# A change to a kernel

A Trainium2 kernel in raw Bass. Each change is traced through the code before it is run; then its result is given, and at the end why.

## The inputs

From the reference program:

~~~python
D_MODEL = 1024
BATCH = 1
SEQ = 256
DEPTH = 1
MEM_LEN = 256
HEAD_DIM = 64
MIX_WIDTH = D_MODEL
DA_WIDTH = MIX_WIDTH // 2
SB_WIDTH = MIX_WIDTH - DA_WIDTH
DA_HEADS = DA_WIDTH // (2 * HEAD_DIM)
DA_V = 2 * HEAD_DIM
SB_HEADS = SB_WIDTH // HEAD_DIM
DA_Q_COLS = DA_HEADS * 2 * HEAD_DIM
DA_K_COLS = DA_HEADS * 2 * HEAD_DIM
DA_V_COLS = DA_HEADS * DA_V
SB_COLS = SB_HEADS * HEAD_DIM
IN_COLS = DA_Q_COLS + DA_K_COLS + DA_V_COLS + 3 * SB_COLS
ROT_DIM = HEAD_DIM // 4
ROPE_THETA = 500000.0
X_HEADS = 4
X_HEAD_DIM = D_MODEL // X_HEADS
D_FF = 4 * D_MODEL
Q_BLOCK = 128
EPS = 1e-6
ROPE_THETA_2 = 10000.0
NORM_EPS = 1e-6
NEG = -1e30
NSA_HEADS = 12
NSA_KV_GROUPS = 3
NSA_HPG = NSA_HEADS // NSA_KV_GROUPS
CMP_BLOCK = 32
CMP_STRIDE = 16
CMP_HIDDEN = 256
SLC_BLOCK = 64
SLC_TOPK = 16
WIN_SIZE = 512
SLC_Q_BLOCK = 64
WIN_Q_BLOCK = 128
DIL_PAIRS = ((128, 1), (512, 4), (2048, 16))
DIL_GROUPS = len(DIL_PAIRS)
DIL_HPG = 4
DIL_HEADS = DIL_GROUPS * DIL_HPG
def setup_inputs(seed=0):
    out = dict(first_inputs(seed))
    for name, value in second_inputs(seed + 1).items():
        if name != "x":
            out[name + "_2"] = value
    return out
def setup_inputs(seed=0):
    import zlib
    import numpy as np
    out = dict(_drawn_inputs(seed))
    spreads = {}
    factors = {'lambda_k1': 3.127,
     'lambda_q2': 3.306,
     'g_subln': 4.834,
     'g_cross': 8.0,
     'g_mem': 8.0,
     'g_mlp': 3.211,
     'norm1_g_2': 7.557,
     'q_norm_a_2': 8.0,
     'k_norm_cmp_2': 8.0,
     'k_norm_slc_2': 8.0,
     'k_norm_win_2': 8.0,
     'cmp_k_pos_2': 5.913,
     'q_norm_b_2': 8.0,
     'k_norm_b_2': 8.0,
     'norm2_g_2': 8.825,
     'cmp_v_pos_2': 6.064}
    for name, (base, spread) in spreads.items():
        noise = np.random.default_rng([zlib.crc32(name.encode()), seed]).standard_normal(out[name].shape)
        drawn = base * np.exp(spread * noise) if base else spread * noise
        out[name] = __import__('jax').numpy.asarray(drawn.astype(out[name].dtype))
    for name, factor in factors.items():
        out[name] = (out[name] * factor).astype(out[name].dtype)
    return out
~~~

## The kernel

This version passes the check below. Parts that the changes do not touch are left out, as marked.

~~~python
import math
from contextlib import ExitStack
import numpy as np
import concourse.bass as bass
from concourse import mybir
D = 1024
S = 256
P = 128
NT = S // P
KT = D // P
HD = 64
EPS = 1e-6
NEG = -1e30
FF = 4 * D
CMP_N = (S - 32) // 16 + 1
DIL = ((128, 1), (512, 4), (2048, 16))
QA, KC, VC, KS, VS, KW, VW, GA, QB, KB, VB, GM = (
# ... lines 18 to 20 left out
C_ID, C_TRI, C_ONE = 0, 128, 256
C_CS2, C_SN2 = 384, 448
C_CMA, C_CMM = 512, 542
C_KCC, C_KCS = 572, 604
C_INV = 636
C_SMALL = 644
C_CAUS, C_STR, C_DIL = 644, 772, 900
C_ALL = C_DIL + 3 * 384
def constants():
# ... lines 30 to 49 left out
    for g, (win, dil) in enumerate(DIL):
        for t in range(NT):
            d = (t * P + i)[:, None] - np.arange((t + 1) * P)[None, :]
            ok = (d >= 0) & (d % dil == 0) & (d <= win)
            at = C_DIL + 384 * g + P * t
            c[:, at:at + P * (t + 1)] = np.where(ok, 0.0, NEG)
    return c
def build(nc, a, out):
    f32, f32r, bf16, i32 = (mybir.dt.float32, mybir.dt.float32r, mybir.dt.bfloat16, mybir.dt.int32)
    ALU, ACT, AX = mybir.AluOpType, mybir.ActivationFunctionType, mybir.AxisListType
    ctx = ExitStack()
    with ctx:
        def sb(name, shape, dt=f32):
            return ctx.enter_context(nc.sbuf_tensor(name, shape, dt))
        def sem(name):
            return ctx.enter_context(nc.semaphore(name))
        RAW = [sb(f"raw{i}", [P, 2048]) for i in range(3)]
# ... lines 67 to 72 left out
        gbuf = [sb(f"gain{i}", [P, D]) for i in range(2)]
        cst = sb("cst", [P, C_SMALL])
        mbf = sb("mbf", [P, P + C_ALL - C_SMALL], bf16)
        AR = sb("arena", [P, 16712])
        ST = sb("small", [P, 1710])
        posi = sb("posi", [P, NT], i32)
        PS = ctx.enter_context(nc.psum_tensor("ps", [P, 4096], f32))
        st_at = [0]
        def small(n):
            st_at[0] += n
            assert st_at[0] <= 1710, st_at[0]
            return ST[:, st_at[0] - n:st_at[0]]
        def bank(b, n=1):
            return PS[:, 512 * b:512 * (b + n)]
        ident = cst[:, C_ID:C_ID + P]
# ... lines 88 to 98 left out
        pr1 = [AR[:, 12288 + 512 * i:12800 + 512 * i] for i in range(4)]
        sbz = [AR[:, 0:768], AR[:, 14336:15104]]
        sba = [AR[:, 768:1536], AR[:, 15104:15872]]
        comb1 = AR[:, 15872:16384]
        sq1 = AR[:, 12288:13312]
        qxT = AR[:, 0:2048]
        u2 = AR[:, 0:2 * GM].rearrange("p (t c) -> p t c", t=NT)
        qT = AR[:, 8520:10056]
# ... lines 107 to 116 stand in the diff
        pr2 = [AR[:, 14664 + 512 * i:15176 + 512 * i] for i in range(4)]
        ta = AR[:, 14664:16200]
        act_q = AR[:, 14664:15688]
        comb2 = gbuf[1][:, 0:256]
        g45 = AR[:, 8520:9544]
        sq_junk = AR[:, 14664:15688]
        sqb = xn[:, :, :].rearrange("p t c -> p (t c)")[:, 0:1536]
        eps = small(1)
        marks = small(40)
# ... lines 126 to 135 left out
        lame = small(2)
        nlam = small(1)
        gsub = small(128)
        ss_s, y0_s, rs_s = small(8), small(8), small(8)
        posf = small(2)
        ang = small(32)
        rn = small(32)
        scs = small(32)
        rp = AR[:, 14336:14848]
# ... lines 145 to 151 stand in the diff
        smax = small(24)
        cden = small(24)
# ... lines 154 to 165 stand in the diff
        msk_loaded, misc_loaded = sem("msk_loaded"), sem("misc_loaded")
        gain_loaded = [sem(f"gain_loaded{i}") for i in range(7)]
        out_stored = sem("out_stored")
        hi_done = sem("hi_done")
# ... lines 170 to 175 left out
        tb_done = sem("tb_done")
        tb_hi = sem("tb_hi")
        tb_evac = sem("tb_evac")
# ... lines 179 to 194 left out
        sub_sq, sub_y0 = sem("sub_sq"), sem("sub_y0")
        z_done, z_ln = sem("z_done"), sem("z_ln")
        z_sp, z_cum, z_at, z_pv = sem("z_sp"), sem("z_cum"), sem("z_at"), sem("z_pv")
        up_evac = sem("up_evac")
# ... lines 199 to 208 stand in the diff
        dl_weights, dl_mixed = sem("dl_weights"), sem("dl_mixed")
        pool_step = sem("pool_step")
        bank_done = sem("bank_done")
        diag_ready = sem("diag_ready")
# ... lines 213 to 252 left out
        IN2 = len(strips)
# ... lines 254 to 373 left out
        def scores_of(n):
            half = bank(4 - 2 * (n % 2), 2).rearrange("p (r x) -> p r x", r=2)[:, :, 0:256]
# ... lines 376 to 387 left out
        def _(sp):
            sp.dma_start(h[:, :, :], a["x"].rearrange("o (t p) d -> p (o t) d", p=P)).then_inc(x_loaded, 16)
            sp.dma_start(gbuf[0][:, :], gain_src(0)).then_inc(gain_loaded[0], 16)
            sp.dma_start(cst[:, :], a["cst"][:, 0:C_SMALL]).then_inc(cst_loaded, 16)
# ... lines 392 to 404 left out
            for n, (src, size, s) in enumerate(halves):
# ... lines 406 to 433 left out
                if n == 4:
                    sp.dma_start(AR[:, 0:C_ALL - C_SMALL], a["cst"][:, C_SMALL:C_ALL]).then_inc(msk_loaded, 16)
# ... lines 436 to 444 left out
        def _(pool):
            for s in range(NS):
                if s == IN2 + 13:
                    pool.wait_ge(dl_weights, 1)
                    for t in range(NT):
# ... lines 450 to 454 left out
                        G.tensor_tensor(u2[:, t, 512:768], u2[:, t, 512:768], u2[:, t, 768:1024],
                                        ALU.add).then_inc(pool_step, 1)
                        pool.wait_ge(pool_step, 2 * t + 2)
                        G.tensor_tensor(xn[:, t, 768:1024], u2[:, t, 512:768], u2[:, t, 1024:1280],
                                        ALU.add).then_inc(dl_mixed, 1)
# ... lines 460 to 473 left out
        def _(act):
            chain = [0]
            def link(ins):
                chain[0] += 1
                ins.then_inc(act_step, 1)
                act.wait_ge(act_step, chain[0])
            def norm_stats(i, src):
# ... lines 481 to 488 left out
                nc.scalar.activation(y0_n[:, c], nr_n[:, c], ACT.Exp, scale=-0.5).then_inc(norm_sq, 1)
            strip_n = [0]
            def hi(s, part=None):
                assert s == strip_n[0]
                strip_n[0] += part != 0
                if s >= 2 and part != 1:
                    act.wait_ge(strip_done, s - 1)
                for q, n in enumerate(half_of[s]):
                    if part is not None and q != part:
                        continue
                    raw_wait(act, n)
                    for c0, c1 in pieces(q, halves[n][1]):
                        nc.scalar.activation(HI[s % 2][:, 2048 * q + c0:2048 * q + c1], RAW[n % 3][:, c0:c1],
                                             ACT.Copy).then_inc(hi_done, 1)
            tb = [0]
            fill = [0]
            def fill_hi():
                buf, done = FILLS[fill[0]]
                act.wait_ge(strip_done, done)
                for b in range(4):
                    t, kh = b // 2, b % 2
                    act.wait_ge(tb_done, tb[0] + 1)
# ... lines 511 to 540 left out
            act.wait_ge(tb_done, 4)
# ... lines 542 to 546 left out
            nc.scalar.activation(lame, lams, ACT.Exp).then_inc(lam_exp, 1)
# ... lines 548 to 557 left out
            for half in range(2):
# ... lines 559 to 570 left out
                if half == 0:
                    act.wait_ge(sub_sq, 1)
                    link(nc.scalar.activation(y0_s, ss_s, ACT.Ln, scale=1.0 / P, bias=eps))
                    nc.scalar.activation(y0_s, y0_s, ACT.Exp, scale=-0.5).then_inc(sub_y0, 1)
                    hi(9, 1)
                for j in (2 * half, 2 * half + 1):
# ... lines 577 to 579 left out
                    nc.scalar.activation(wide(sba[j % 2]), z_bank(j), ACT.Exp).then_inc(z_at, 1)
# ... lines 581 to 615 left out
            def head_stats(i, col, heads):
# ... lines 617 to 619 left out
                nc.scalar.activation(v, u2[:, :, col:col + 64 * heads], ACT.Square).then_inc(hn_sq, 1)
                act.wait_ge(hn_ss, i + 1)
                m = 2 * heads
                link(nc.scalar.activation(y0_h[:, 0:m], ss_h[:, 0:m], ACT.Ln, scale=1.0 / HD, bias=eps))
                nc.scalar.activation(y0_h[:, 0:m], y0_h[:, 0:m], ACT.Exp, scale=-0.5).then_inc(hn_y0, 1)
            hi(IN2 + 3)
            act.wait_ge(evac_done, strips[IN2 + 1]["evac"])
            head_stats(0, QA, 12)
            hi(IN2 + 4)
            hi(IN2 + 5)
            act.wait_ge(evac_done, strips[IN2 + 3]["evac"])
# ... lines 631 to 641 stand in the diff
            act.wait_ge(evac_done, strips[IN2 + 5]["evac"])
            head_stats(3, QB, 12)
            hi(IN2 + 8)
# ... lines 645 to 653 stand in the diff
                if n - U_A in (1, 2):
                    hi(IN2 + 12, n - U_A - 1)
                if n - U_A in (14, 15):
                    hi(IN2 + 13, n - U_A - 14)
# ... lines 658 to 660 left out
                if n == U_N + 4:
                    act.wait_ge(dl_arg, 1)
                    nc.scalar.activation(dl[1], dl[1], ACT.Exp).then_inc(dl_exp, 1)
# ... lines 664 to 667 left out
            for c, w in ((QB, 1536), (QA, 512)):
                nc.scalar.activation(u2[:, :, c:c + w], u2[:, :, c:c + w], ACT.Sigmoid).then_inc(gates_sig, 1)
# ... lines 670 to 679 left out
        def _(dve):
# ... lines 681 to 684 left out
            def link(ins):
                chain[0] += 1
                ins.then_inc(dve_step, 1)
                dve.wait_ge(dve_step, chain[0])
            def signal(sm, n):
                cell = marks[:, marked[0]:marked[0] + 1]
                marked[0] += 1
                assert marked[0] <= marks.shape[1]
                V.tensor_copy(cell, eps).then_inc(sm, n)
            def newton(r, ss, y0, width):
                n = ss.shape[1]
                p = ss.shape[0]
                m, q = t_nr1[0:p, 0:n], t_nr2[0:p, 0:n]
                V.tensor_scalar(m, ss, 1.0 / width, EPS, ALU.mult, ALU.add).then_inc(dve_step, 1)
                chain[0] += 1
                link(V.scalar_tensor_tensor(q, y0, -0.5, y0, ALU.mult, ALU.mult))
                link(V.tensor_tensor(q, q, m, ALU.mult))
                link(V.scalar_tensor_tensor(r, q, 1.5, y0, ALU.add, ALU.mult))
            def bc(ap, shape):
                return ap.broadcast_to(shape)
# ... lines 705 to 718 left out
            def fill_lo():
                buf, done = FILLS[fill[0]]
                dve.wait_ge(strip_done, done)
                for b in range(4):
# ... lines 723 to 728 left out
                    V.tensor_tensor(dst, src, sub, ALU.subtract).then_inc(tb_evac, 1)
                    tb[0] += 1
                fill[0] += 1
            def tb_take(fn, last=None):
                dve.wait_ge(tb_done, tb[0] + 1)
                fn(bank(4 + tb[0] % 4)).then_inc(tb_evac, 1)
                tb[0] += 1
                dve.wait_ge(tb_evac, tb[0])
            def evac(s, dst, scale=None, rows=None, rb=False):
# ... lines 738 to 742 left out
                if rows is not None:
                    V.tensor_tensor(dst, src, bc(rows.unsqueeze(2), [P, NT, d["w"]]), ALU.mult).then_inc(evac_done, 1)
                elif rb:
                    V.scalar_tensor_tensor(dst.rearrange("p (c u) -> p c u", u=S),
                                           src.rearrange("p (c u) -> p c u", u=S), scale,
                                           bc(rB.unsqueeze(1), [P, 4, S]), ALU.mult, ALU.mult).then_inc(evac_done, 1)
                elif scale is None:
                    V.tensor_copy(dst, src).then_inc(evac_done, 1)
                else:
                    V.tensor_scalar(dst, src, scale, None, ALU.mult).then_inc(evac_done, 1)
# ... lines 753 to 777 left out
            def broadcast_rstd(i, dst):
# ... lines 779 to 784 left out
                V.tensor_scalar(rB, dst[:, 0:S], -1.0, None, ALU.mult).then_inc(rb_taken, 1)
# ... lines 786 to 790 left out
            for b in range(4):
                t, c = b // 2, slice(512 * (b % 2), 512 * (b % 2) + 512)
                V.tensor_tensor(xn[:, t, c], h[:, t, c], gbuf[0][:, c], ALU.mult).then_inc(xn_ready, 1)
            signal(norm_used, 1)
            fill_lo()
            for n_hi, raw, c0, c1 in ((2, 0, 1024, 2048), (3, 1, 2048, 4096)):
                dve.wait_ge(hi_done, n_hi)
                V.tensor_tensor(LO[0][:, c0:c1], RAW[raw][:, c0 - 2048 * raw:c1 - 2048 * raw],
                                HI[0][:, c0:c1].bitcast(f32), ALU.subtract).then_inc(lo_first, 1)
            dve.wait_ge(msk_loaded, 16)
            V.tensor_copy(mbf[:, P:], AR[:, 0:C_ALL - C_SMALL]).then_inc(masks_ready, 1)
            V.tensor_copy(identb, ident).then_inc(masks_ready, 1)
# ... lines 803 to 824 left out
            V.tensor_reduce(lams, lamp.rearrange("p (a c) -> p a c", a=2), AX.X, ALU.add).then_inc(lam_arg, 1)
            def rope1(u):
# ... lines 827 to 830 left out
                sn = bc(sc[:, 0].unsqueeze(2), [P, NT, 8, 8])
# ... lines 832 to 837 left out
                V.tensor_tensor(x2, tmp[2], tmp[3], ALU.add).then_inc(qk_ready, 1)
# ... lines 839 to 852 left out
            def unit_loop(n0, n1, post, hook):
                for i in range(n0, n1 + 2):
                    if i < n1:
                        u = units[i]
                        dve.wait_ge(sc_done, i + 1)
                        V.tensor_reduce(den_of(i)[1], scores_of(i), AX.X, ALU.max, negate=True).then_inc(mx_done, 1)
                    if n0 <= i - 1 < n1:
# ... lines 860 to 862 left out
                        V.tensor_copy(units[i - 1]["pr"][2 + (i - 1) % 2], bank(6)).then_inc(pt_done, 1)
# ... lines 864 to 867 left out
            def post_diff(n, u):
# ... lines 869 to 874 left out
                V.tensor_tensor(w.rearrange("p (s c) -> p s c", c=P), o,
                                bc(coef[:, 0:k].unsqueeze(2), [P, k, P]), ALU.mult).then_inc(post_done, 1)
# ... lines 877 to 885 left out
            dve.wait_ge(tb_done, 8)
# ... lines 887 to 891 left out
            def sub_norm():
                ya = xn[:, :, 0:512]
                link(V.tensor_tensor(sq1.rearrange("p (t c) -> p t c", t=NT), ya, ya, ALU.mult))
                V.tensor_reduce(ss_s, sq1.rearrange("p (s c) -> p s c", c=P), AX.X, ALU.add).then_inc(sub_sq, 1)
# ... lines 896 to 901 left out
            for half in range(2):
                for j in (2 * half, 2 * half + 1):
                    dve.wait_ge(z_ln, j + 1)
                    V.scalar_tensor_tensor(wide(sbz[j % 2]), z_bank(j), 0.0, wide(sbz[j % 2]),
                                           ALU.max, ALU.add).then_inc(z_sp, 1)
# ... lines 907 to 910 left out
            for t in range(NT):
                V.tensor_copy(xn[:, t, 512:1024], bank(2 + t)).then_inc(xn_ready, 2)
# ... lines 913 to 920 left out
            def post_cross(n, u):
                k = 2
                link(V.reciprocal(coef[:, 0:k].rearrange("p (r s) -> p r s", r=2), den_of(n)[0]))
                o = bank(7).rearrange("p (s c) -> p s c", c=256)
                y = xn[:, u["t"], 256 * u["hs"][0]:256 * u["hs"][0] + 512].rearrange("p (s c) -> p s c", c=256)
                V.tensor_tensor(y, o, bc(coef[:, 0:k].unsqueeze(2), [P, k, 256]), ALU.mult).then_inc(post_done, 1)
                dve.wait_ge(post_done, n + 1)
# ... lines 928 to 933 stand in the diff
            row_scale(3)
            broadcast_rstd(3, bank(0))
            def activate(j, done, a0, abuf, i=None):
                def at(count, per_turn):
                    return count if i is None else i * per_turn + count
                dve.wait_ge(strip_done, at(done, 4))
                V.scalar_tensor_tensor(act_q.rearrange("p (c u) -> p c u", u=S),
                                       bank(4 + 2 * (j % 2), 2).rearrange("p (c u) -> p c u", u=S), 0.0,
                                       bc(rB.unsqueeze(1), [P, 4, S]), ALU.max, ALU.mult).then_inc(up_evac, 1)
                n = a0 + j + 1
                dve.wait_ge(up_evac, at(n, 2))
                V.tensor_tensor(act_q, act_q, act_q, ALU.mult).then_inc(sq_ready, 1)
                dve.wait_ge(sq_ready, at(n, 2))
                dve.wait_ge(a_hi, at(n, 2))
                c = slice(1024 * (j % 2), 1024 * (j % 2) + 1024)
                V.tensor_tensor(XL[abuf][:, c], act_q, XH[abuf][:, c].bitcast(f32), ALU.subtract).then_inc(a_lo, 1)
                dve.wait_ge(a_lo, at(n, 2))
# ... lines 951 to 973 left out
            def head_norm(i, col, heads, gain, outs):
# ... lines 975 to 989 left out
                V.tensor_reduce(ss_h[:, 0:2 * heads], sqb[:, 0:n].rearrange("p (s c) -> p s c", c=HD),
                                AX.X, ALU.add).then_inc(hn_ss, 1)
# ... lines 992 to 1002 left out
                signal(hn_done, 1)
            def u2_evac(c):
                evac(IN2 + c, u2[:, :, 512 * c:512 * c + strips[IN2 + c]["w"]], rows=r45)
            def dup_views(buf):
                v = buf.rearrange("p (t g d c) -> p t g d c", t=NT, g=3, d=2)
                return [v[:, :, :, 0, :], v[:, :, :, 1, :]]
            u2_evac(0)
            u2_evac(1)
# ... lines 1011 to 1096 stand in the diff
            dve.wait_ge(tb_done, tb[0] + 1)
            src = bank(4 + tb[0] % 4)[:, 0:48].rearrange("p (g c) -> p g c", g=3)[:, :, 0:15]
            kb = kcB.rearrange("p (g z c) -> p g z c", g=3, z=2)
            link(V.tensor_copy(kb[0:64, :, 0, 0:15], src[0:64]))
            V.tensor_copy(kb[64:128, :, 1, 0:15], src[64:128]).then_inc(tb_evac, 1)
            tb[0] += 1
            dve.wait_ge(tb_evac, tb[0])
# ... lines 1104 to 1112 stand in the diff
            cmm = cst[:, C_CMM:C_CMM + 30].rearrange("p (t c) -> p t c", t=NT)
            tb_take(lambda src: V.tensor_tensor(
                s4, src[:, 0:384].rearrange("p (t m c) -> p t m c", t=NT, m=12)[:, :, :, 0:15],
                bc(cma.unsqueeze(2), [P, NT, 12, CMP_N]), ALU.add))
            link(V.tensor_reduce(smax, s3, AX.X, ALU.max))
            V.tensor_tensor(s3, s3, bc(smax.unsqueeze(2), [P, 24, CMP_N]), ALU.subtract).then_inc(cs_arg, 1)
            link(V.memset(pc, 0.0))
            dve.wait_ge(cs_exp, 1)
            link(V.tensor_reduce(cden, s3, AX.X, ALU.add))
# ... lines 1122 to 1126 left out
            V.tensor_tensor(pc.rearrange("p (s c) -> p s c", c=32)[:, :, 0:15], s3,
                            bc(cden.unsqueeze(2), [P, 24, CMP_N]), ALU.mult).then_inc(pc_ready, 1)
# ... lines 1129 to 1132 left out
            for b in range(3):
# ... lines 1134 to 1136 left out
                else:
                    dve.wait_ge(tb_done, tb[0] + 1)
                    src = bank(4 + tb[0] % 4)
                    link(V.tensor_copy(xn[:, t, c:768], src[:, 0:768 - c]))
                    V.tensor_copy(xn[:, t + 1, 0:c + 512 - 768], src[:, 768 - c:512]).then_inc(tb_evac, 1)
                    tb[0] += 1
                    dve.wait_ge(tb_evac, tb[0])
# ... lines 1144 to 1147 left out
            def post_nsa(n, u):
# ... lines 1149 to 1155 left out
                V.tensor_tensor(w.rearrange("p (s c) -> p s c", c=64),
                                bank(7)[:, 0:64 * k].rearrange("p (s c) -> p s c", c=64),
                                bc(coef[:, 0:k].unsqueeze(2), [P, k, 64]), ALU.mult).then_inc(post_done, 1)
# ... lines 1159 to 1163 left out
            def post_dil(n, u):
                k = len(u["segs"])
                c = 512 + 64 * u["hs"][0]
                V.tensor_copy(u2[:, u["t"], c:c + 64 * k].rearrange("p (s r c) -> p r s c", r=2, c=64),
                              bank(7)[:, 0:64 * k].rearrange("p (r s c) -> p r s c", r=2, c=64)).then_inc(post_done, 1)
            gate_cols = [QB, QB + 512, QB + 1024, QA]
            def gate_evac(g):
# ... lines 1171 to 1173 left out
                V.tensor_tensor(u2[:, :, gate_cols[g]:gate_cols[g] + 512], src,
                                bc(r45.unsqueeze(2), [P, NT, 512]), ALU.mult).then_inc(evac_done, 1)
# ... lines 1176 to 1183 left out
            def dilation_max():
# ... lines 1185 to 1187 left out
                V.tensor_tensor(lse, lse, bc(d8v[0].unsqueeze(2), [P, NT, 3, 4]), ALU.subtract).then_inc(dl_arg, 1)
# ... lines 1189 to 1213 left out
            for b in range(4):
# ... lines 1215 to 1220 left out
                V.tensor_tensor(xn[:, t, c], xn[:, t, c], gb, ALU.add).then_inc(xn_ready, 1)
# ... lines 1222 to 1230 left out
        def _(pe):
            T = nc.tensor
# ... lines 1233 to 1242 left out
            def three(dst, xh, xl, wh, wl, start, stop, w_stationary):
                pairs = [(xh, wh), (xh, wl), (xl, wh)] if not w_stationary else [(xh, wh), (xl, wh), (xh, wl)]
# ... lines 1245 to 1253 left out
            def strip(s, first=0, last=None, fill_waits={}, i=None):
                def at(count, per_turn):
# ... lines 1256 to 1262 left out
                if first == 0:
                    pe.wait_ge(lo_done, at(los(half_of[s][0]), 8))
                    if m == "up":
                        if d["j"] >= 2 or ups[0] >= 8:
                            pe.wait_ge(up_evac, at(ups[0] - 1, 2))
# ... lines 1268 to 1270 left out
                    if m == "down":
                        a_n[0] += 1
                        pe.wait_ge(a_lo, at(a_n[0], 2))
                b0 = 4 + 2 * (d["j"] % 2) if m == "up" else d.get("pair", 0)
                for n_step, (o, k) in enumerate(steps[first:last]):
                    if n_step in fill_waits:
                        pe.wait_ge(tb_evac, fill_waits[n_step])
                    if s == 0 and first + n_step == 0:
                        pe.wait_ge(lo_first, 1)
                    if first + n_step == (2 if m in ("acc", "down", "mixed") else 4):
                        pe.wait_ge(lo_done, at(los(half_of[s][1]), 8))
# ... lines 1282 to 1308 left out
            def tb_bank():
                n = tb[0]
                if n >= 4:
                    pe.wait_ge(tb_evac, n - 3)
                tb[0] += 1
                return bank(4 + n % 4)
            def fill(k, posts={}):
                for b in range(4):
# ... lines 1317 to 1324 left out
                    last.then_inc(tb_done, 1)
                fills[0] += 1
            def broadcast_rstd(dst):
                bcasts[0] += 1
                pe.wait_ge(diag_ready, 2 * bcasts[0])
                T.matmul(dst[:, 0:S], negones, diag, start=True, stop=True).then_inc(rb_done, 1)
            def head_T(src, n_pairs):
                for b in range(n_pairs // 2):
                    dst = tb_bank()
                    for q in range(4):
                        pair, t = 2 * b + q // 2, q % 2
                        last = T.transpose(dst[:, P * q:P * q + P], src(pair, t), ident)
                    last.then_inc(tb_done, 1)
# ... lines 1338 to 1381 left out
            def row_strips(s):
                strip(s, fill_waits={0: tb[0] - 3, 8: tb[0] - 1})
                pe.wait_ge(tb_evac, tb[0])
# ... lines 1385 to 1399 left out
            strip(0, fill_waits={0: tb[0] - 2, 8: tb[0]})
# ... lines 1401 to 1412 left out
            pe.wait_ge(tb_evac, tb[0])
# ... lines 1414 to 1472 left out
            pe.wait_ge(tb_evac, tb[0])
# ... lines 1474 to 1481 left out
            pe.wait_ge(tb_evac, tb[0])
# ... lines 1483 to 1485 left out
            strip(IN2, fill_waits={0: tb[0] - 2, 8: tb[0]})
            for c in range(1, 4):
                strip(IN2 + c)
            dst = tb_bank()
# ... lines 1490 to 1497 stand in the diff
            pe.wait_ge(at_ready, 2)
            dst = tb_bank()
            pe.wait_ge(w1_loaded, 16 * len(W1_PARTS))
            raw_wait(pe, RAW_W1)
            w1 = [[RAW[RAW_W1 % 3][:, 256 * k:256 * k + 256] for k in range(8)], []]
            for place, name, _, nk in W1_PARTS:
# ... lines 1504 to 1519 stand in the diff
            dst = tb_bank()
            for kv in range(2):
                for g in range(3):
# ... lines 1523 to 1542 stand in the diff
                    c = 16 * (12 * t + 2 * pair)
                    last = T.matmul(dst[:, c:c + 32], qT[:, 256 * pair + P * t:256 * pair + P * t + P],
# ... lines 1545 to 1557 stand in the diff
                for q in (2 * b, 2 * b + 1):
                    last = T.matmul(dst[:, 256 * (q % 2):256 * (q % 2) + 256], pcT[:, P * q:P * q + P],
                                    vcB[:, 256 * (q % 3):256 * (q % 3) + 256], start=True, stop=True)
# ... lines 1561 to 1567 stand in the diff
            def hook2(i):
                k = i - U_A
                if k == 0:
                    pe.wait_ge(evac_done, strips[IN2 + 10]["evac"])
                if k < 13:
                    strip(IN2 + 11, 16 * k // 13, 16 * (k + 1) // 13)
                elif 14 <= k < 28:
                    strip(IN2 + 12, 16 * (k - 14) // 14, 16 * (k - 13) // 14)
# ... lines 1576 to 1582 left out
            pe.wait_ge(tb_evac, tb[0])
            mlp_products(MLP2, NS)
def _pieces():
    rest, out = 2 * math.pi, []
    for bits in (8, 9, 9):
        e = math.floor(math.log2(rest))
        q = 2.0 ** (e - bits + 1)
        p = math.floor(rest / q) * q
        out.append(p)
        rest -= p
# ... lines 1593 to 1599 stand in the diff
        "cmp_k_pos_2", "cmp_k_w1_2", "cmp_k_w2_2", "cmp_v_pos_2", "cmp_v_w1_2", "cmp_v_w2_2",
        "q_norm_b_2", "k_norm_b_2", "w_o_a_2", "w_o_b_2", "w_out_2", "norm2_g_2", "w_up_2", "w_down_2"]
def kernel(**inputs):
    import numpy as _np
# ... lines 1604 to 1608 left out
    for name in _INS:
        v = _np.ascontiguousarray(inputs[name])
        arrays[f"in_{name}"] = v
        aps[name] = nc.dram_tensor(f"in_{name}", v.shape, _mybir.dt.from_np(v.dtype), kind="ExternalInput").ap()
    arrays["in_cst"] = constants()
    aps["cst"] = nc.dram_tensor("in_cst", arrays["in_cst"].shape, _mybir.dt.float32, kind="ExternalInput").ap()
# ... lines 1615 to 1618 left out
~~~

## The check

Each version is built for the chip and then run in the instruction-level simulator with its race detector on. The run must end, and the outputs must be finite and agree with the reference within bounds. A version can fail by a data race, a semaphore race, a deadlock, NaN or inf, wrong values, a read of memory that it has not written, or a refusal by the build. The simulator fills memory that was never written with NaN and refuses most reads of bytes that still belong to an earlier tile.

## Change 1, to the kernel above

~~~diff
--- before.py
+++ after.py
@@ -107,10 +107,9 @@
         kT = AR[:, 10056:11592]
         qbT = AR[:, 11592:13128]
         kbT = AR[:, 13128:14664]
-        kdup = [AR[:, 11592:12360], AR[:, 12360:13128]]
-        cdup = AR[:, 13128:14664]
-        kc2 = AR[:, 11592:13128]
-        AT = AR[:, 13128:14568]
+        kcx = AR[:, 11592:13896]
+        kc2 = kcx[:, 256:1792]
+        kdup = [AR[:, 13896:14664], AR[:, 15048:15816]]
         vcB = AR[:, 13128:13896]
         pc = AR[:, 11592:12360]
         pcT = AR[:, 12360:13128]
@@ -145,7 +144,7 @@
         gq = small(6 * 64)
         T1, T2 = gbuf[1][:, 256:384], gbuf[1][:, 384:512]
         ss_h, y0_h, rs_h = small(24), small(24), small(24)
-        pe2 = small(32)
+        posh = small(4)
         vecs = small(128)
         w2sb = sb("w2sb", [P, 2, 2, 64])
         sgn = small(72)
@@ -154,12 +153,13 @@
         dl = [small(24) for _ in range(4)]
         d8 = [small(8) for _ in range(3)]
         cwork = gbuf[0][:, :]
-        hx, hu, hg = cwork[:, 0:180], cwork[:, 180:360], cwork[:, 360:540]
-        kcn = cwork[0:15, 0:192]
-        kcd = cwork[0:15, 192:576]
+        hx, hu = cwork[:, 0:192], cwork[:, 192:384]
+        kva, ksq = cwork[0:15, 0:192], cwork[0:15, 192:384]
+        kcd = gbuf[1][0:15, 512:896]
+        kcT1, kcT2 = cwork[0:15, 672:736], cwork[0:15, 736:800]
+        kvb = cwork[0:15, 800:992]
         kcB = cwork[:, 576:672]
         hrow = cwork[:, 768:1024]
-        ktmp = cwork[:, 816:1008]
         scb = gbuf[1][:, 512:872]
         raw_loaded = [sem(f"raw_loaded{i}") for i in range(3)]
         x_loaded, mem_loaded, cst_loaded = sem("x_loaded"), sem("mem_loaded"), sem("cst_loaded")
@@ -199,10 +199,10 @@
         sq_ready = sem("sq_ready")
         a_hi, a_lo = sem("a_hi"), sem("a_lo")
         hn_sq, hn_ss, hn_y0, hn_done = sem("hn_sq"), sem("hn_ss"), sem("hn_y0"), sem("hn_done")
-        at_ready, ge_arg, ge_exp, hid_ready = (sem("at_ready"), sem("ge_arg"), sem("ge_exp"),
+        at_ready, ge_arg, ge_sig, hid_ready = (sem("at_ready"), sem("ge_arg"), sem("ge_sig"),
                                                sem("hid_ready"))
-        kc_ss, kc_y0, kc_ready = sem("kc_ss"), sem("kc_y0"), sem("kc_ready")
-        sg_arg, sg_exp = sem("sg_arg"), sem("sg_exp")
+        kc_sq, kc_ss, kc_y0, kc_ready = sem("kc_sq"), sem("kc_ss"), sem("kc_y0"), sem("kc_ready")
+        sg_sig = sem("sg_sig")
         cs_arg, cs_exp, pc_ready = sem("cs_arg"), sem("cs_exp"), sem("pc_ready")
         dl_den, dl_ln, dl_arg, dl_exp = sem("dl_den"), sem("dl_ln"), sem("dl_arg"), sem("dl_exp")
         gates_in, gates_sig = sem("gates_in"), sem("gates_sig")
@@ -631,11 +631,14 @@
             head_stats(1, KS, 3)
             head_stats(2, KW, 3)
             hi(IN2 + 6)
-            act.wait_ge(sg_arg, 1)
-            nc.scalar.activation(sgn, sgn, ACT.Exp, scale=-1.0).then_inc(sg_exp, 1)
+            nc.scalar.activation(sgn.rearrange("p (t c) -> p t c", t=NT), u2[:, :, GA:GA + 36],
+                                 ACT.Sigmoid).then_inc(sg_sig, 1)
             act.wait_ge(ge_arg, 1)
-            nc.scalar.activation(hu, hu, ACT.Exp).then_inc(ge_exp, 1)
+            nc.scalar.activation(hu, hu, ACT.Sigmoid, scale=2.0 * math.sqrt(2.0 / math.pi)).then_inc(ge_sig, 1)
             hi(IN2 + 7)
+            act.wait_ge(tb_done, TB_W2)
+            act.wait_ge(hid_ready, 1)
+            nc.scalar.activation(ksq, bank(4 + (TB_W2 - 1) % 4)[0:15, 0:192], ACT.Square).then_inc(kc_sq, 1)
             act.wait_ge(kc_ss, 1)
             link(nc.scalar.activation(y0_h[0:15, 0:3], ss_h[0:15, 0:3], ACT.Ln, scale=1.0 / HD, bias=eps[0:15, :]))
             nc.scalar.activation(y0_h[0:15, 0:3], y0_h[0:15, 0:3], ACT.Exp, scale=-0.5).then_inc(kc_y0, 1)
@@ -645,9 +648,9 @@
             act.wait_ge(evac_done, strips[IN2 + 6]["evac"])
             head_stats(4, KB, 12)
             hi(IN2 + 9)
+            hi(IN2 + 10)
             act.wait_ge(cs_arg, 1)
             nc.scalar.activation(scb[:, :], scb[:, :], ACT.Exp).then_inc(cs_exp, 1)
-            hi(IN2 + 10)
             hi(IN2 + 11)
             for n in range(U_A, NU):
                 exps(n)
@@ -928,6 +931,8 @@
                 signal(xn_ready, 1)
             unit_loop(U_X, U_A, post_cross, lambda i: None)
             fill_lo()
+            V.memset(kcx[:, 0:256], 0.0)
+            V.memset(kcx[:, 1792:2304], 0.0)
             residual(15, gbuf[1])
             signal(norm_used, 1)
             fill_lo()
@@ -1011,86 +1016,84 @@
             x = u2[:, :, QA:QA + 768].rearrange("p t (m c) -> p t m c", c=HD)
             head_norm(0, QA, 12, 0, [x])
             u2_evac(2)
-            for kv, col in ((0, KC), (1, VC)):
-                for o in dup_views(cdup[:, 768 * kv:768 * kv + 768]):
-                    link(V.tensor_copy(o, u2[:, :, col:col + 192].rearrange("p t (g c) -> p t g c", g=3)))
             signal(at_ready, 1)
             u2_evac(3)
-            gv = sgn.rearrange("p (t c) -> p t c", t=NT)
-            V.tensor_scalar(gv, u2[:, :, GA:GA + 36], -80.0, None, ALU.max).then_inc(sg_arg, 1)
-            tb_take(lambda src: V.tensor_copy(pe2, src[:, 0:32]))
-            for b in range(3):
+            pos = [kcx[:, c:c + 32].rearrange("p (y z) -> p y z", z=2)[:, :, 0] for c in (0, 1792)]
+            dve.wait_ge(tb_done, tb[0] + 1)
+            src = bank(4 + tb[0] % 4)
+            V.tensor_copy(pos[0], src[:, 0:16])
+            V.tensor_copy(pos[1], src[:, 16:32]).then_inc(tb_evac, 1)
+            tb[0] += 1
+            for p0, n in ((0, 2), (2, 1)):
                 dve.wait_ge(tb_done, tb[0] + 1)
-                src = bank(4 + tb[0] % 4)
-                link(V.tensor_copy(kc2[0:64, 512 * b:512 * b + 512], src[0:64, :]))
-                V.tensor_copy(kc2[64:128, 512 * b:512 * b + 512].rearrange("p (g u) -> p g u", u=S)[:, :, 0:S - 1],
-                              src[64:128, :].rearrange("p (g u) -> p g u", u=S)[:, :, 1:S]).then_inc(tb_evac, 1)
+                src = bank(4 + tb[0] % 4)[:, 0:S * n].rearrange("p (i u) -> p i u", u=S)
+                dst = kc2[:, 512 * p0:512 * p0 + 512 * n].rearrange("p (i x u) -> p i x u", x=2, u=S)
+                for x in range(2):
+                    rows = src[64 * x:64 * x + 64]
+                    V.tensor_copy(dst[0:64, :, x, :], rows)
+                    last = V.tensor_copy(dst[64:128, :, x, 0:S - 1], rows[:, :, 1:S])
+                last.then_inc(tb_evac, 1)
                 tb[0] += 1
-                dve.wait_ge(tb_evac, tb[0])
-            for kv in range(2):
-                at = AT[:, 720 * kv:720 * kv + 720].rearrange("p (y g c) -> p y g c", y=16, g=3)
-                src = kc2[:, 768 * kv:768 * kv + 768].rearrange("p (g c y z) -> p y g c z", g=3, y=8, z=2)
-                for th in range(2):
-                    pe = pe2[:, 16 * kv + 8 * th:16 * kv + 8 * th + 8]
-                    link(V.tensor_tensor(at[:, 8 * th:8 * th + 8], src[:, :, :, th:th + CMP_N, 0],
-                                         bc(pe.unsqueeze(2).unsqueeze(2), [P, 8, 3, CMP_N]), ALU.add))
+            dve.wait_ge(tb_evac, tb[0])
             signal(at_ready, 1)
             for b in range(3):
                 tb_take(lambda src: V.tensor_scalar(qT[:, 512 * b:512 * b + 512], src, 0.125, None, ALU.mult))
             head_norm(1, KS, 3, 1, dup_views(kdup[0]))
             head_norm(2, KW, 3, 2, dup_views(kdup[1]))
             u2_evac(4)
-            link(V.memset(hrow, 0.0))
-            dve.wait_ge(tb_done, tb[0] + 1)
-            src = bank(4 + tb[0] % 4)
-            link(V.tensor_copy(hrow[0:45, :], src[0:45, 0:256]))
-            V.tensor_copy(hrow[64:109, :], src[64:109, 0:256]).then_inc(tb_evac, 1)
-            tb[0] += 1
+            tb_take(lambda src: V.tensor_copy(hrow, src[:, 0:256]))
+            signal(kc_ready, 1)
             V.memset(vcB, 0.0)
             V.memset(kcB, 0.0)
-            tb_take(lambda src: V.tensor_copy(
-                hx.rearrange("p (v h c) -> p h v c", v=2, h=2),
-                src[:, 0:256].rearrange("p (h v c) -> p h v c", h=2, v=2)[:, :, :, 0:45]))
-            link(V.tensor_tensor(hg, hx, hx, ALU.mult))
-            link(V.tensor_scalar(hg, hg, 0.044715, 1.0, ALU.mult, ALU.add))
-            link(V.tensor_tensor(hg, hg, hx, ALU.mult))
-            V.tensor_scalar(hu, hg, -2.0 * math.sqrt(2.0 / math.pi), 80.0, ALU.mult, ALU.min).then_inc(ge_arg, 1)
-            dve.wait_ge(ge_exp, 1)
-            link(V.tensor_scalar(hu, hu, 1.0, None, ALU.add))
-            link(V.reciprocal(hu, hu))
+            hx4 = hx.rearrange("p (h v m) -> p h v m", h=2, v=2)
+            dve.wait_ge(tb_done, tb[0] + 1)
+            src = bank(4 + tb[0] % 4)[:, 0:256].rearrange("p (h r) -> p h r", h=2)
+            p4 = posh.rearrange("p (h v) -> p h v", h=2)
+            link(V.tensor_copy(p4, src[:, :, 0:113:112]))
+            V.tensor_tensor(hx4, src[:, :, 16:112].rearrange("p h (v m) -> p h v m", v=2),
+                            bc(p4.unsqueeze(3), [P, 2, 2, 48]), ALU.add).then_inc(tb_evac, 1)
+            tb[0] += 1
+            dve.wait_ge(tb_evac, tb[0])
+            link(V.scalar_tensor_tensor(hu, hx, 0.044715, hx, ALU.mult, ALU.mult))
+            V.scalar_tensor_tensor(hu, hu, 1.0, hx, ALU.add, ALU.mult).then_inc(ge_arg, 1)
+            gk = gq[0:15, 320:384]
+            cc, sn = cst[0:15, C_KCC:C_KCC + 32], cst[0:15, C_KCS:C_KCS + 32]
+            V.tensor_tensor(kcT1.rearrange("p (h f) -> p h f", h=2), bc(cc.unsqueeze(1), [15, 2, 32]),
+                            gk.rearrange("p (h f) -> p h f", h=2), ALU.mult)
+            V.scalar_tensor_tensor(kcT2[:, 0:32], sn, -1.0, gk[:, 32:64], ALU.mult, ALU.mult)
+            link(V.tensor_tensor(kcT2[:, 32:64], sn, gk[:, 0:32], ALU.mult))
+            dve.wait_ge(ge_sig, 1)
             V.tensor_tensor(hx, hx, hu, ALU.mult).then_inc(hid_ready, 1)
             u2_evac(5)
             dve.wait_ge(tb_done, tb[0] + 1)
+            assert tb[0] + 1 == TB_W2, tb[0]
             src = bank(4 + tb[0] % 4)
-            link(V.tensor_copy(kcn, src[0:15, 0:192]))
+            k3 = src[0:15, 0:192].rearrange("p (g c) -> p g c", g=3)
+            ka = kva.rearrange("p (g c) -> p g c", g=3)
+            kd = kcd.rearrange("p (g d c) -> p g d c", g=3, d=2)
+            kv = kvb.rearrange("p (g c) -> p g c", g=3)
             vg = vcB.rearrange("p (g i c) -> p g i c", g=3, i=4)
             vsrc = src[:, 256:448].rearrange("p (g c) -> p g c", g=3)
+            V.tensor_tensor(ka, k3, bc(kcT1.unsqueeze(1), [15, 3, 64]), ALU.mult)
+            for z in range(2):
+                V.tensor_tensor(kv[:, :, 32 * z:32 * z + 32], k3[:, :, 32 - 32 * z:64 - 32 * z],
+                                bc(kcT2[:, 32 * z:32 * z + 32].unsqueeze(1), [15, 3, 32]), ALU.mult)
+            dve.wait_ge(kc_sq, 1)
+            V.tensor_reduce(ss_h[0:15, 0:3], ksq.rearrange("p (g c) -> p g c", g=3), AX.X, ALU.add).then_inc(kc_ss, 1)
             for i in range(3):
-                link(V.tensor_copy(vg[32 * i:32 * i + 15, :, i, :], vsrc[32 * i:32 * i + 15]))
+                V.tensor_copy(vg[32 * i:32 * i + 15, :, i, :], vsrc[32 * i:32 * i + 15])
             V.tensor_copy(vg[96:111, :, 3, :], vsrc[96:111]).then_inc(tb_evac, 1)
             tb[0] += 1
             dve.wait_ge(tb_evac, tb[0])
-            kt_ = ktmp[0:15, :]
-            link(V.tensor_tensor(kt_, kcn, kcn, ALU.mult))
-            V.tensor_reduce(ss_h[0:15, 0:3], kt_.rearrange("p (g c) -> p g c", g=3), AX.X, ALU.add).then_inc(kc_ss, 1)
+            link(V.tensor_tensor(kva, kva, kvb, ALU.add))
+            dve.wait_ge(kc_y0, 1)
+            newton(rs_h[0:15, 0:3], ss_h[0:15, 0:3], y0_h[0:15, 0:3], HD)
+            for d in range(2):
+                last = V.tensor_tensor(kd[:, :, d], ka, bc(rs_h[0:15, 0:3].unsqueeze(2), [15, 3, HD]), ALU.mult)
+            last.then_inc(kc_ready, 1)
+            dve.wait_ge(kc_ready, 2)
             for b in range(3):
                 tb_take(lambda src: V.tensor_copy(kT[:, 512 * b:512 * b + 512], src))
-            dve.wait_ge(kc_y0, 1)
-            newton(rs_h[0:15, 0:3], ss_h[0:15, 0:3], y0_h[0:15, 0:3], HD)
-            k3 = kcn.rearrange("p (g c) -> p g c", g=3)
-            link(V.tensor_tensor(k3, k3, bc(rs_h[0:15, 0:3].unsqueeze(2), [15, 3, HD]), ALU.mult))
-            link(V.tensor_tensor(k3, k3, bc(gq[0:15, 320:384].unsqueeze(1), [15, 3, HD]), ALU.mult))
-            kd = kcd.rearrange("p (g d c) -> p g d c", g=3, d=2)
-            t3 = kt_.rearrange("p (g c) -> p g c", g=3)
-            cc, sn = cst[0:15, C_KCC:C_KCC + 32], cst[0:15, C_KCS:C_KCS + 32]
-            for z in range(2):
-                mine, other = k3[:, :, 32 * z:32 * z + 32], k3[:, :, 32 - 32 * z:64 - 32 * z]
-                link(V.tensor_tensor(t3[:, :, 0:32], mine, bc(cc.unsqueeze(1), [15, 3, 32]), ALU.mult))
-                link(V.tensor_tensor(t3[:, :, 32:64], other, bc(sn.unsqueeze(1), [15, 3, 32]), ALU.mult))
-                for d in range(2):
-                    link(V.tensor_tensor(kd[:, :, d, 32 * z:32 * z + 32], t3[:, :, 0:32], t3[:, :, 32:64],
-                                         ALU.add if z else ALU.subtract))
-            signal(kc_ready, 1)
             x = u2[:, :, QB:QB + 768].rearrange("p t (m c) -> p t m c", c=HD)
             head_norm(3, QB, 12, 3, [x])
             u2_evac(6)
@@ -1104,9 +1107,7 @@
             signal(kc_ready, 1)
             head_norm(4, KB, 12, 4, [u2[:, :, KB:KB + 768].rearrange("p t (m c) -> p t m c", c=HD)])
             u2_evac(7)
-            dve.wait_ge(sg_exp, 1)
-            link(V.tensor_scalar(sgn, sgn, 1.0, None, ALU.add))
-            link(V.reciprocal(sgn, sgn))
+            dve.wait_ge(sg_sig, 1)
             s4 = scb[:, :].rearrange("p (t m c) -> p t m c", t=NT, m=12)
             s3 = scb[:, :].rearrange("p (s c) -> p s c", c=CMP_N)
             cma = cst[:, C_CMA:C_CMA + 30].rearrange("p (t c) -> p t c", t=NT)
@@ -1490,8 +1491,13 @@
             pe.wait_ge(misc_loaded, 16 * 16)
             T.transpose(dst[:, 0:32], vecs[0:32, :], ident[0:32, 0:32]).then_inc(tb_done, 1)
             pe.wait_ge(at_ready, 1)
-            cd = [cdup[:, 768 * i:768 * i + 768].rearrange("p (t g c) -> p t g c", t=NT, g=3) for i in range(2)]
-            head_T(lambda pair, t: cd[pair // 3][:, t, pair % 3, :], 6)
+            for pairs in ((0, 1), (2,)):
+                dst = tb_bank()
+                for q, pair in enumerate(pairs):
+                    for t in range(NT):
+                        c = KC + P * pair
+                        last = T.transpose(dst[:, P * (2 * q + t):P * (2 * q + t) + P], u2[:, t, c:c + P], ident)
+                last.then_inc(tb_done, 1)
             pe.wait_ge(hn_done, 1)
             head_T(lambda pair, t: u2[:, t, QA + P * pair:QA + P * pair + P], 6)
             strip(IN2 + 4)
@@ -1504,16 +1510,17 @@
                 w1[name == "cmp_v_w1_2"] += [place[:, k, :] for k in range(nk)]
             for k in range(16):
                 for kv in range(2):
-                    last = T.matmul(dst[64 * kv:64 * kv + 45, 0:256], AT[:, 720 * kv + 45 * k:720 * kv + 45 * k + 45],
-                                    w1[kv][k], start=k == 0, stop=k == 15)
+                    c = 1024 * kv + 16 * (k // 8) + 2 * (k % 8)
+                    last = T.matmul(dst[64 * kv:64 * kv + 64, 0:256], kcx[:, c:c + 1009:16], w1[kv][k],
+                                    start=k == 0, stop=k == 15)
                     if k == 7 and kv == 0:
                         last.then_inc(raw_used, 1)
             last.then_inc(tb_done, 1)
             strip(IN2 + 5, 0, 8)
-            pe.wait_ge(tb_evac, tb[0])
+            pe.wait_ge(kc_ready, 1)
             dst = tb_bank()
             for half in range(2):
-                last = T.transpose(dst[:, P * half:P * half + 109], hrow[0:109, P * half:P * half + P], ident[0:109, 0:109])
+                last = T.transpose(dst[:, P * half:P * half + P], hrow[:, P * half:P * half + P], ident)
             last.then_inc(tb_done, 1)
             strip(IN2 + 5, 8)
             pe.wait_ge(hid_ready, 1)
@@ -1523,20 +1530,20 @@
                     for i in range(1 if kv == 0 else 4):
                         o = dst[32 * i:32 * i + 15, 256 * kv + 64 * g:256 * kv + 64 * g + 64]
                         for half in range(2):
-                            c = 90 * kv + 45 * half + 15 * g
+                            c = 96 * half + 48 * kv + 16 * g
                             last = T.matmul(o, hx[:, c:c + 15], w2sb[:, kv, half, :], start=half == 0, stop=half == 1)
             last.then_inc(tb_done, 1)
             pe.wait_ge(hn_done, 3)
             kd = [b.rearrange("p (t g c) -> p t g c", t=NT, g=3) for b in kdup]
             head_T(lambda pair, t: kd[pair // 3][:, t, pair % 3, :], 6)
             strip(IN2 + 6)
-            pe.wait_ge(kc_ready, 1)
+            pe.wait_ge(kc_ready, 2)
             dst = tb_bank()
             for g in range(3):
                 last = T.transpose(dst[:, 16 * g:16 * g + 15], kcd[:, P * g:P * g + P], ident[0:15, 0:15])
             last.then_inc(tb_done, 1)
             strip(IN2 + 7)
-            pe.wait_ge(kc_ready, 2)
+            pe.wait_ge(kc_ready, 3)
             dst = tb_bank()
             for t in range(NT):
                 for pair in range(6):
@@ -1545,13 +1552,14 @@
                                     kcB[:, 32 * (pair // 2):32 * (pair // 2) + 32], start=True, stop=True)
             last.then_inc(tb_done, 1)
             strip(IN2 + 8)
+            strip(IN2 + 9)
             pe.wait_ge(pc_ready, 1)
             for lo4, hi4 in ((0, 4), (4, 6)):
                 dst = tb_bank()
                 for q in range(lo4, hi4):
                     last = T.transpose(dst[:, P * (q - lo4):P * (q - lo4) + P], pc[:, P * q:P * q + P], ident)
                 last.then_inc(tb_done, 1)
-            strip(IN2 + 9)
+            strip(IN2 + 10, 0, 8)
             pe.wait_ge(pc_ready, 2)
             dsts = [tb_bank() for _ in range(3)]
             for b, dst in enumerate(dsts):
@@ -1561,7 +1569,7 @@
                 last.then_inc(tb_done, 1)
             pe.wait_ge(hn_done, 4)
             head_T(lambda pair, t: u2[:, t, QB + P * pair:QB + P * pair + P], 6)
-            strip(IN2 + 10)
+            strip(IN2 + 10, 8)
             pe.wait_ge(hn_done, 5)
             head_T(lambda pair, t: u2[:, t, KB + P * pair:KB + P * pair + P], 6)
             pe.wait_ge(tb_evac, tb[0])
@@ -1593,7 +1601,8 @@
     return out + [float(np.float32(rest))]
 TWO_PI = _pieces()
 PI_LOW = float(np.nextafter(np.float32(math.pi), np.float32(0)))
-TB_Y2 = 58
+TB_Y2 = 57
+TB_W2 = TB_Y2 - 16
 _INS = ["x", "mem", "positions", "g_mix", "w_in", "lambda_q1", "lambda_k1", "lambda_q2", "lambda_k2",
         "g_subln", "w_out", "g_cross", "g_mem", "w_xq", "w_xkv", "w_xo", "g_mlp", "w_up", "w_down",
         "g_final", "norm1_g_2", "w_in_2", "q_norm_a_2", "k_norm_cmp_2", "k_norm_slc_2", "k_norm_win_2",
~~~

### Trace

1. Hunks in order.
- Layout: `kcx` is AR 11592:13896, `kc2` its columns 256:1792. `kdup` moves to 13896:14664 and 15048:15816; `cdup` and `AT` go.
- `pe2` becomes `posh`. The `cwork` scratch is recut; `kcd` moves to gbuf[1] 512:896.
- Semaphores: `ge_sig`, `sg_sig`, `kc_sq` appear; `ge_exp`, `sg_arg`, `sg_exp` go.
- ACT: sigmoids replace exps, a Square reads PSUM, and `hi(IN2 + 10)` moves before `cs_arg`.
- DVE: two memsets of `kcx`, a new position and window path, and fused norm and rope of compressed K.
- PE: two transpose banks instead of three, a strided W1 operand, `kc_ready` waits 1/2/3, and strips IN2+9 and IN2+10 moved.
- `TB_Y2` is 57, `TB_W2` is 41.

2. W1 operand: `kcx[:, c:c + 1009:16]`, `c = 1024 * kv + 16 * (k // 8) + 2 * (k % 8)`. The count is 64.
- For kv=0, c equals 2k. Row m=0 is column 2k, which is `pos[0]` entry k. Row m=16 is column 256+2k, window 0 of group 0. Row 63 with k=15 is column 1038, inside written `kc2`.
- For kv=1, rows 0 to 47 are columns 1024 to 1776 plus 2k. Row 48 is 1792+2k, which is `pos[1]`. Row 63 with k=15 is 2062, below 2304 and covered by `V.memset(kcx[:, 1792:2304], 0.0)`.

Is column 255 of each block, never written on partitions 64:128, read? Every column read is even, so no.

3. Filling `kc2`. Pairs (0,1) go to one bank at `P * (2 * q + t)`, and pair 2 to the next. Pair 0 carries groups 0 and 1 of K, pair 1 carries K2 and V0, pair 2 carries V1 and V2, taking VC as KC+192. The destination view `(i x u)` puts group 2·pair+x at 256 times that index, which matches. For x=1 the copy reads partitions 64:128 and writes 0:64. Both starts are quadrant boundaries with 64 partitions, and the Trainium skill's Vector engine page tracks input and output start quadrants separately. Column shift `rows[:, :, 1:S]` supplies the odd token.

4. Do the memsets meet live data or get overwritten? Columns 13384:13896 lie in `pr1[2]` and `pr1[3]`. The memset follows `unit_loop(U_X, U_A, ...)`, whose last post follows the last unit. The addresses used between there and W1 are in omitted lines, so survival of the zero rows cannot be confirmed. A change there would only alter unused rows 1 to 15 and 49 to 63, and window 15, none of which reach `hx[:, c:c + 15]`; pos columns are written afterwards.

5. `vcB` overlaps `kcx` from 13128. Its memset follows `tb_take(... hrow ...)`, which waits for the W1 bank's `tb_done`, so the W1 reads are over.

6. `hrow`: all 128 rows are written, since outputs are 0:64 and 64:128. `signal(kc_ready, 1)` follows, and PE waits 1 before transposing. In the transposed bank, per half, r=0 and r=112 are the positions (64+48=112). `src[:, :, 0:113:112]` picks exactly those. `16:112` as (v m) gives m=48 each. The W2 index `96 * half + 48 * kv + 16 * g` agrees with `(h v m)`.

7. GELU: hu = (1+0.044715x²)x, then sigmoid with scale 2√(2/π), times x. This is the tanh form the old exp path computed. The chain is `link`, `ge_arg`, `ge_sig`, `hid_ready`; each read has its wait.

8. Rope: kcT1 = cos·g in both halves; kcT2 = −sin·g_hi, then sin·g_lo. kvb takes the other half times these, and the sum is scaled by rs. This equals gain, then rotation. kcT2 and kvb overlap `hrow`; its PE transposes ended before the DVE wait for the following bank. kva overlaps `hx`; W2 matmuls end at tb_done 41, which DVE waits for. The table writes are unlinked until the final `link`, whose wait covers earlier in-order DVE work.

9. Bank counts: after W2 come 3 (kdup), 1 (kcd), 1 (scores), 2 (pc), 3, 3, 3, which is 16. 41+16=57, one below 58 as one bank was removed. The DVE assert is consistent with it.

10. Square: ACT waits `tb_done` 41 and `hid_ready`, then reads bank 4, partitions 0:15, into `ksq` (old `hu`). DVE, after the same `tb_done`, issues `V.tensor_tensor(ka, k3, ...)` and two `kv` products on that bank, before `dve.wait_ge(kc_sq, 1)`. Nothing orders the ACT read with these three. The Trainium skill's PSUM page says two engines in one bank and quadrant at once collide, reads against reads included. This is a genuine chip hazard. The values are only read, so a byte-level race rule sees no conflict; a bank-level rule would. It stays open as the main risk. The next PE write is safe: `tb_evac` 41 comes after `kc_sq`.

11. Semaphores: `kc_ready` goes 1 (hrow), 2 (kcd), 3 (kcB), and PE waits 1, 2, 3. `kc_ss` after `kc_sq`, then `kc_y0`, then `newton`: no cycle. Marker cells: one signal added and one removed, so 40 still suffices.

12. `sgn` sigmoid reads GA to GA+36, at 1920:1956 if the groups are packed, within strip IN2+3, whose evacuation ACT has waited for. `dve.wait_ge(sg_sig, 1)` guards the use.

13. kdup[1] starts 384 columns into `ta`. A three-head norm needs 384 columns, ending at 15048; the exact use in `head_norm` is left out. The twelve-head norm 3 overwrites kdup[1] only after the three `kT` takes, hence after the PE reads. `kcd` shares bytes with `scb`; scores arrive only after its transpose.

14. Reordering: `hi(IN2 + 10)` needs strip IN2+8, which PE issues without `cs_exp`, so ACT does not block itself. Strip IN2+9 needs its buffer from IN2+7, evacuated by `u2_evac(7)` before the scores. `strip(IN2 + 10, 0, 8)` now comes before the value products and needs IN2+8's evacuation. Where DVE does that is omitted (1129 to 1132 or 1144 to 1147). In the later place DVE would wait on `tb_done` from products behind the strip, a deadlock. Not decidable from print.

15. Weighing: indices, counts, algebra and overlaps all agree, and redundant-looking waits such as `act.wait_ge(hid_ready, 1)` order the scratch reuse explicitly. The riskiest new access is the ACT Square beside DVE reads of bank 4. Its bytes are protected against rewriting by `dve.wait_ge(kc_sq, 1)` before `tb_evac`, but the two reads overlap freely. If the checker counts read with read, B comes first; a hidden evacuation order is a smaller D risk. The forecast leans narrowly to a pass.

Verdict before the run: it passes the check (chance of passing: 59 in 100).

### Result

The version failed with a data race.

~~~text
PsumBankConflict: PSUM bank conflict (core 0): Activation READ(ps) and the earlier DVE READ(ps) both use PSUM bank 4, partitions 0-31, and nothing orders them: the earlier instruction is DVE instruction #333 and engine Activation is only synchronized with DVE instructions through #329.
Prior Instruction I-2621 : DVE TensorTensor out=[dt.float32@gain0_set+832:[[1024, 15], [64, 3], [1, 32]]] in=[dt.float32@ps_set+2048:[[4096, 15], [64, 3], [1, 32]], dt.float32@gain0_set+768:[[1024, 15], [0, 3], [1, 32]]] op=AluOpType.mult 
Current Instruction I-1572 : ACT Activation wait:S[hid_ready]>=1 out=[dt.float32@gain0_set+192:[[1024, 15], [1, 192]]] in=[dt.float32@ps_set+2048:[[4096, 15], [1, 192]], 0, 1, 0] func=ActivationFunctionType.Square  update:S[kc_sq]++1
~~~

## Trying a fix

Step 10 found this: Activation's Square (I-1572, `ksq`) reads bank 4 while DVE TensorTensor #333 (I-2621, a `kvb` product) reads it too, and ACT is ordered only through #329. A repair must place `dve.wait_ge(kc_sq, 1)` ahead of all three DVE products.

~~~diff
--- before.py
+++ after.py
@@ -1075,9 +1075,9 @@
             vg = vcB.rearrange("p (g i c) -> p g i c", g=3, i=4)
             vsrc = src[:, 256:448].rearrange("p (g c) -> p g c", g=3)
+            dve.wait_ge(kc_sq, 1)
             V.tensor_tensor(ka, k3, bc(kcT1.unsqueeze(1), [15, 3, 64]), ALU.mult)
             for z in range(2):
                 V.tensor_tensor(kv[:, :, 32 * z:32 * z + 32], k3[:, :, 32 - 32 * z:64 - 32 * z],
                                 bc(kcT2[:, 32 * z:32 * z + 32].unsqueeze(1), [15, 3, 32]), ALU.mult)
-            dve.wait_ge(kc_sq, 1)
             V.tensor_reduce(ss_h[0:15, 0:3], ksq.rearrange("p (g c) -> p g c", g=3), AX.X, ALU.add).then_inc(kc_ss, 1)
             for i in range(3):
~~~

With the wait first, every DVE read of this bank follows the Square, and `tb_evac` still follows both. No signal lies between the old and new places, so ACT needs nothing that DVE now withholds, and no count changes. What remains is a fault the race may have hidden: the early `strip(IN2 + 10, 0, 8)` rests on an evacuation in left-out lines. That risk is smaller than the case for a pass. Chance of passing: 83 in 100.

The patched version passed the check.

The run confirms that no conflict or second fault is left under the check; the patched version was not run on a chip. The patch cures the fault: every DVE read of this bank now follows the Square. It gives up the overlap of the three products with the Square. The copies in partitions 32 and up use other quadrants, so they could be placed ahead of the wait, provided that the `tb_evac` increment stays on an instruction after it, since it frees the bank for PE. The try's "must" is too strong: a semaphore raised by DVE after the three products, on which ACT waits before the Square, would order the reads as well.

## Why change 1 failed

The deciding rule, stated by the message and by the Trainium skill's PSUM page, is that two engines in one bank and quadrant conflict even when both only read. Before the change DVE alone read the W2 outputs: it copied the K part to `kcn` and squared that. On a chip, where such reads coincide, the page reports `PSUM_COLLISION`, status 1004 and wrong data for the readers.

The trace in hindsight. Step 10 found the exact pair and wrote "Nothing orders the ACT read with these three". It then discounted the finding with "a byte-level race rule sees no conflict". Step 15 went on to forecast a pass although the two reads "overlap freely".

What was assumed without checking is that the check might look at bytes alone. The check's text speaks of a race detector and nowhere limits it to bytes, and step 10 itself cited the page's rule on reads against reads. Step 15's "protected against rewriting" was true but answered a different hazard.

Step 14 left a deadlock open around `strip(IN2 + 10, 0, 8)`. The patched version keeps that placement and passes, so the simulator met no deadlock there. The recounted addresses, the 16 later banks and `TB_Y2` = 57 hold.

To carry over. When a change gives a second engine a read of a PSUM bank, check that a semaphore orders it against every access by the other engine in the same bank and 32-partition quadrant, reads included. A wait does not order the reads that its own engine issued before it.
